# A change to a kernel

A Trainium2 kernel in raw Bass. Each change is traced through the code before it is run; then its result is given, and at the end why.

## The inputs

From the reference program:

~~~python
D_MODEL = 1024
BATCH = 1
SEQ = 256
DEPTH = 1
C_CONV = D_MODEL
K_CONV = 31
HEAD_DIM = 64
N_HEADS = D_MODEL // HEAD_DIM
N_KV_HEADS = N_HEADS // 8
GROUP = N_HEADS // N_KV_HEADS
WINDOW = 128
Q_BLOCK = 128
N_EXPERTS = 32
TOP_K = 4
D_FF = D_MODEL
SWIGLU_LIMIT = 7.0
SWIGLU_ALPHA = 1.702
MOE_BLOCK = 128
EPS = 1e-5
N_GLU = 2 * C_CONV
N_Q = N_HEADS * HEAD_DIM
N_KV = N_KV_HEADS * HEAD_DIM
N_GATE = 2 * D_MODEL
N_IN = N_GLU + N_Q + 2 * N_KV + N_GATE
kernel_name = "hybrid_conformer_swa_sink_alibi_moe"
_drawn_inputs = setup_inputs
def setup_inputs(seed: int = 0) -> dict:
    key = jax.random.key(seed)
    ks = jax.random.split(key, 26)
    f = jnp.float32
    nrm = lambda k, shape, s: jax.random.normal(k, shape, f) * s
    D, F, E = D_MODEL, D_FF, N_EXPERTS
    return {
        "x": nrm(ks[0], (BATCH, SEQ, D), 1.0),
        "g_mix": 1.0 + nrm(ks[1], (D,), 0.05),
        "w_in": nrm(ks[2], (D, N_IN), D ** -0.5),
        "b_in": nrm(ks[3], (N_IN,), 0.02),
        "conv_w": nrm(ks[4], (K_CONV, C_CONV), K_CONV ** -0.5),
        "conv_b": nrm(ks[5], (C_CONV,), 0.02),
        "conv_ln_g": 1.0 + nrm(ks[6], (C_CONV,), 0.05),
        "conv_ln_b": nrm(ks[7], (C_CONV,), 0.02),
        "w_conv_out": nrm(ks[8], (C_CONV, D), C_CONV ** -0.5),
        "b_conv_out": nrm(ks[9], (D,), 0.02),
        "attn_sinks": nrm(ks[10], (N_HEADS,), 0.5),
        "w_attn_out": nrm(ks[11], (N_Q, D), N_Q ** -0.5),
        "b_attn_out": nrm(ks[12], (D,), 0.02),
        "w_out": nrm(ks[13], (D, D), D ** -0.5),
        "g_ffn": 1.0 + nrm(ks[14], (D,), 0.05),
        "w_router": nrm(ks[15], (D, E), D ** -0.5),
        "b_router": nrm(ks[16], (E,), 0.01),
        "w_gate": nrm(ks[17], (E, D, F), D ** -0.5),
        "b_gate": nrm(ks[18], (E, F), 0.02),
        "w_up": nrm(ks[19], (E, D, F), D ** -0.5),
        "b_up": nrm(ks[20], (E, F), 0.02),
        "w_down": nrm(ks[21], (E, F, D), F ** -0.5),
        "b_down": nrm(ks[22], (E, D), 0.02),
        "g_final": 1.0 + nrm(ks[23], (D,), 0.05),
    }
def setup_inputs(seed=0):
    import zlib
    import numpy as np
    out = dict(_drawn_inputs(seed))
    spreads = {}
    factors = {'conv_ln_b': 3.074, 'b_gate': 6.501, 'b_up': 8.0, 'b_down': 6.139}
    for name, (base, spread) in spreads.items():
        noise = np.random.default_rng([zlib.crc32(name.encode()), seed]).standard_normal(out[name].shape)
        drawn = base * np.exp(spread * noise) if base else spread * noise
        out[name] = __import__('jax').numpy.asarray(drawn.astype(out[name].dtype))
    for name, factor in factors.items():
        out[name] = (out[name] * factor).astype(out[name].dtype)
    return out
~~~

## The kernel

This version passes the check below. Parts that the changes do not touch are left out, as marked.

~~~python
import concourse.bass as bass
from concourse import mybir
from contextlib import ExitStack
P = 128
D = 1024
T = 256
TT = T // P
C = D // P
KTAPS = 31
HD = 64
NH = 16
NE = 32
TOPK = 4
CAP = 64
EPS = 1e-5
LIMIT = 7.0
ALPHA = 1.702
SCALE = HD ** -0.5
SLOPES = [2.0 ** (-8.0 * (h + 1) / NH) for h in range(NH)]
NEG = -1e30
EXTRA = T * TOPK // CAP - 1
PASSES = T // CAP
NBLK = NE + EXTRA
SLOTS = 12
PIECE = 2048
COLS = PIECE // C
KPP = PIECE // D
N_GLU, N_Q, N_KV = 2 * D, D, 2 * 2 * HD
GLU_COLS = [off + COLS * i for i in range(D // COLS) for off in (0, D)]
IN_COLS = GLU_COLS + [N_GLU + COLS * i for i in range((N_Q + N_KV + 2 * D) // COLS)]
NZ = len(IN_COLS)
N_GLUP = len(GLU_COLS)
N_QP = N_Q // COLS
KV_PIECE = N_GLUP + N_QP
GATE0 = KV_PIECE + 1
NO = D // COLS
NW = D // (P * KPP)
# ... lines 38 to 40 left out
FRONT = WOUT0 + NW
MPE = 3 * NW
MORE = 8
MSLOTS = SLOTS + MORE
CYCLE = 5
assert CYCLE * MPE % MSLOTS == 0
VEC = {}
# ... lines 48 to 50 left out
    VEC[_name] = (_row, _n // P)
    _row += _n // P
VROWS = _row
def build(nc, t_in, out):
    f32, bf16, i32 = mybir.dt.float32, mybir.dt.bfloat16, mybir.dt.int32
    ALU = mybir.AluOpType
    ACT = mybir.ActivationFunctionType
    X = mybir.AxisListType.X
    ctx = ExitStack()
    with ctx:
        def sb(name, shape, dt=f32):
            return ctx.enter_context(nc.sbuf_tensor(name, shape, dt))
        def sem(name):
            return ctx.enter_context(nc.semaphore(name))
        ring = sb("ring", [P, SLOTS, PIECE])
        x = sb("x_tok", [P, TT, D])
        xh = sb("x_normed", [P, TT, D])
        hT = sb("hT", [P, C, T])
        u = sb("u_padded", [P, C, KTAPS - 1 + T])
        cv = sb("conv_out", [P, C, T])
        gates = sb("gates", [P, 2 * C, T])
        qT = sb("qT", [P, C, T])
        kpad = sb("kT_zero_padded", [P, 4, T])
        vT = sb("vT", [P, T])
        v = sb("v_tok", [P, TT, P])
        attn = sb("attention_work", [P, 9 * 4 * P])
        sc = attn[:, 0:6 * 4 * P].rearrange("p (b j s) -> p b j s", b=2, j=4)
        pt = attn[:, 6 * 4 * P:].rearrange("p (k s) -> p k s", k=3)
        vrows = attn[0:VROWS, 0:P]
        cw = attn[:, P:P + C * KTAPS].rearrange("p (c k) -> p c k", c=C)
        spare = sb("spare_piece", [P, PIECE])
        sigb = sb("glu_sigmoid", [P, 2, 2, T])
        vecs = sb("vectors", [P, VROWS])
        rows_d = sb("conv_w_rows_then_biases", [2 * NE, D])
        cwrows = rows_d[0:KTAPS, :]
        ident = sb("ident", [P, P])
        ident4 = sb("four_idents", [P, NE])
        ones = sb("ones", [P, P])
        ones_h = sb("ones_bf16", [P, P], bf16)
        before = sb("strictly_before", [P, P], bf16)
# ... lines 91 to 114 left out
        def over(t, off, *dims):
            flat = t[:].rearrange("p a b -> p (a b)") if len(t.shape) == 3 else t[:]
            n = 1
            for d in dims:
                n *= d
            ap = flat[:, off:off + n]
            if len(dims) == 2:
                ap = ap.rearrange("p (a b) -> p a b", a=dims[0])
            if len(dims) == 3:
                ap = ap.rearrange("p (a b c) -> p a b c", a=dims[0], b=dims[1])
            return ap
# ... lines 126 to 135 left out
        more = [spare[:], over(hT, 0, PIECE), over(u, 0, PIECE), attn[:, 0:PIECE], attn[:, PIECE:2 * PIECE],
                over(qT, 0, PIECE), over(gates, 0, PIECE), x[:].rearrange("p t d -> p (t d)")]
# ... lines 138 to 152 left out
        tab2 = over(gates, 1536, EXTRA, (PASSES - 1) * NE)
        rel = over(kpad, 0, PASSES - 1, NE)
        pos, blockno, eids, zero96, enum = (over(kpad, 96, 96), over(kpad, 192, EXTRA), over(kpad, 208, EXTRA),
                                            over(kpad, 224, 96), over(kpad, 320, NE))
        bank = [ctx.enter_context(nc.psum_tensor(f"bank{i}", [P, 512], f32)) for i in range(8)]
        Y = [[bank[2 * t + h] for h in range(2)] for t in range(TT)]
        A, B, G, DN = bank[4], bank[5], bank[6], bank[7]
        ROUTER_BANKS = ((0, 1), (2, 7))
        x_loaded = [sem(f"x_loaded{t}") for t in range(TT)]
        vecs_loaded, small_loaded, k_swapped = sem("vecs_loaded"), sem("small_loaded"), sem("k_swapped")
        bgu_loaded, bdown_loaded, gfin_loaded, out_stored = sem("bgu_loaded"), sem("bdown_loaded"), sem("gfin_loaded"), sem("out_stored")
        moe_full = [sem(f"moe_full{i}") for i in range(MSLOTS)]
        further_full = [sem(f"further_full{i}") for i in range(MPE)]
        slot_full = [sem(f"slot_full{i}") for i in range(SLOTS)]
        piece_done = sem("piece_done")
        consts = sem("consts")
        u_zero, u_ready = sem("u_zero"), sem("u_ready")
        squares, squares_dve, stds = sem("squares"), sem("squares_dve"), sem("stds")
        z_out, gates_on = sem("z_out"), sem("gates_on")
        ln_sq, ln_std, ln_sig = sem("ln_sq"), sem("ln_std"), sem("ln_sig")
        exps, pt_out, ot_out = sem("exps"), sem("pt_out"), sem("ot_out")
        vecsT, cwT, xTp = sem("vecsT"), sem("cwT"), sem("xTp")
        vtr, s_done, pt_done, pv_done, ln_mean, ln_var = (sem("vtr"), sem("s_done"), sem("pt_done"), sem("pv_done"),
                                                          sem("ln_mean"), sem("ln_var"))
        hfT_done, logit_done, rank_done = sem("hfT_done"), sem("logit_done"), sem("rank_done")
        dve = sem("dve_step")
        vecs_out, cw_out, xh_ready, hT_ready, v_out = sem("vecs_out"), sem("cw_out"), sem("xh_ready"), sem("hT_ready"), sem("v_out")
        taps = sem("taps")
        s_masked, p_ready = sem("s_masked"), sem("p_ready")
        ln_cen, ln_z, silu_ready, sums_ready = sem("ln_cen"), sem("ln_z"), sem("silu_ready"), sem("sums_ready")
        residual_done, k_zeroed = sem("residual_done"), sem("k_zeroed")
        mean_out, ident4_ready, parts_done, parts_out = sem("mean_out"), sem("ident4_ready"), sem("parts_done"), sem("parts_out")
        logits_out, x_added, bdown_used = sem("logits_out"), sem("x_added"), sem("bdown_used")
        y_out, mixed_ready, xnew_ready = sem("y_out"), sem("mixed_ready"), sem("xnew_ready")
        hfT_ready, le_ready, member_ready, weights_ready, wT_out = (sem("hfT_ready"), sem("le_ready"), sem("member_ready"),
                                                                sem("weights_ready"), sem("wT_out"))
        le_exp, rstd_ready, cnt_out = sem("le_exp"), sem("rstd_ready"), sem("cnt_out")
        n_ready, ov_ready, ov_step = sem("n_ready"), sem("ov_ready"), sem("ov_step")
        sel_ready, gathered, xg_out, xT_done, xT_ready = sem("sel_ready"), sem("gathered"), sem("xg_out"), sem("xT_done"), sem("xT_ready")
        selw_ready, swT_done, swT_out = sem("selw_ready"), sem("swT_done"), sem("swT_out")
        gmin_ready, sig_ready, act_steps, act_ready = sem("gmin_ready"), sem("sig_ready"), sem("act_steps"), sem("act_ready")
        actT_done, actT_out, yb_out = sem("actT_done"), sem("actT_out"), sem("yb_out")
        y_done, gain_on, ysum_ready, ysum_ready2 = sem("y_done"), sem("gain_on"), sem("ysum_ready"), sem("ysum_ready2")
        def vec(name, c, rows=slice(0, P)):
            return vecs[rows, VEC[name][0] + c:VEC[name][0] + c + 1]
        def by_cols(n):
            return ring[:, n % SLOTS, :].rearrange("p (c n) -> p c n", c=C)
        def by_rows(n):
            return ring[:, n % SLOTS, :].rearrange("p (k n) -> p k n", k=KPP)
        def arrived(eng, n, later=0):
            eng.wait_ge(slot_full[n % SLOTS], 16 * (n // SLOTS + 1) + 16 * later)
        def moe_slot(m):
            s = m % MSLOTS
            if s < SLOTS:
                return by_rows(FRONT + s)
            return more[s - SLOTS].rearrange("p (k n) -> p k n", k=KPP)
        def blocks(eng, run):
            for r in range(CYCLE):
                run(r, r, 0)
            with eng.Fori(1, NE // CYCLE) as cycle:
                for r in range(CYCLE):
                    run(cycle * CYCLE + r, r, cycle)
            for r in range(NE % CYCLE):
                run(NE // CYCLE * CYCLE + r, r, NE // CYCLE)
        block = ctx.enter_context(nc.Block())
        @block.sync
        def _(sp):
            for t in range(TT):
                sp.dma_start(x[:, t, :], t_in["x"][0, t * P:(t + 1) * P, :]).then_inc(x_loaded[t], 16)
            for name, (row, n) in VEC.items():
                sp.dma_start(vrows[row:row + n, :], t_in[name].rearrange("(c p) -> c p", p=P)).then_inc(vecs_loaded, 16)
            sp.dma_start(cwrows, t_in["conv_w"]).then_inc(vecs_loaded, 16)
            def fetch(n, dst, src):
                if n >= SLOTS:
                    sp.wait_ge(piece_done, n - SLOTS + 1)
                sp.dma_start(dst, src).then_inc(slot_full[n % SLOTS], 16)
            w_in = t_in["w_in"].rearrange("(c p) n -> p c n", p=P)
            for n, col in enumerate(IN_COLS):
                fetch(n, by_cols(n), w_in[:, :, col:col + COLS])
            for first, name in ((CONV0, "w_conv_out"), (ATTN0, "w_attn_out")):
                w = t_in[name].rearrange("(c p) n -> p c n", p=P)
                for i in range(NO):
                    fetch(first + i, by_cols(first + i), w[:, :, COLS * i:COLS * (i + 1)])
            w = t_in["w_out"].rearrange("(i k p) n -> i p k n", p=P, k=KPP)
            for i in range(NW):
                fetch(WOUT0 + i, by_rows(WOUT0 + i), w[i])
            def piece_of(e, j):
                w = t_in[("w_gate", "w_up", "w_down")[j // NW]].rearrange("e (i k p) n -> e i p k n", p=P, k=KPP)
                if isinstance(e, int):
                    return w[e, j % NW]
                return w[bass.ds(e, 1), j % NW].rearrange("a p k n -> p (a k) n")
            def load(m, e, j):
                sp.dma_start(moe_slot(m), piece_of(e, j)).then_inc(moe_full[m % MSLOTS], 16)
            def first_piece(m, free, value):
                sp.wait_ge(free, value)
                load(m, m // MPE, m % MPE)
            load(SLOTS, SLOTS // MPE, SLOTS % MPE)
# ... lines 250 to 259 left out
            first_piece(SLOTS + 6, piece_done, FRONT)
            sp.wait_ge(xh_ready, 2 * TT)
            first_piece(SLOTS + 7, x_added, 1)
            def expert_pieces(b, r, cycle):
                for j in range(MPE):
                    if isinstance(b, int) and b * MPE + j < MSLOTS:
                        continue
                    sp.wait_ge(piece_done, b * MPE + (FRONT + j - MSLOTS + 1))
                    load(r * MPE + j, b, j)
            blocks(sp, expert_pieces)
            sp.wait_ge(n_ready, 1)
            n_blocks = sp.value_load(nblk_i[0:1, 0:1], min_val=NE, max_val=NBLK)
            with sp.If(NE < n_blocks):
                sp.wait_ge(ov_ready, 1)
                sp.wait_ge(piece_done, FRONT + NE * MPE)
                with sp.Fori(NE, NBLK) as b:
                    with sp.If(b < n_blocks):
                        e = sp.value_load(eid_i[0:1, bass.ds(b - NE, 1)], min_val=0, max_val=NE - 1)
                        for j in range(MPE):
                            sp.wait_ge(piece_done, b * MPE + (FRONT + j - MPE + 1))
                            sp.dma_start(moe_slot(j), piece_of(e, j)).then_inc(further_full[j], 16)
            for t in range(TT):
                for h, half_ready in enumerate((ysum_ready, ysum_ready2)):
                    sp.wait_ge(half_ready, t + 1)
                    sp.dma_start(out[0, t * P:(t + 1) * P, h * 512:(h + 1) * 512],
                                 ysum[:, t, h * 512:(h + 1) * 512]).then_inc(out_stored, 16)
            sp.wait_ge(out_stored, 16 * 2 * TT)
        @block.gpsimd
        def _(pool):
            own = [0]
            def step(ins):
                own[0] += 1
                ins.then_inc(consts, 1)
                pool.wait_ge(consts, own[0])
            step(pool.memset(ident[:], 0.0))
            step(pool.affine_select(out=ident[:], in_=ident[:], compare_op=ALU.not_equal, fill=1.0, base=0,
                                    pattern=[[-1, P]], channel_multiplier=1))
            step(pool.memset(eps[:], EPS))
            assert own[0] == 3
            pool.memset(u[:, :, 0:KTAPS - 1], 0.0).then_inc(u_zero, 1)
            pool.memset(kpad[:], 0.0).then_inc(k_zeroed, 1)
            pool.dma_start(sinks[:], t_in["attn_sinks"].partition_broadcast(P)).then_inc(small_loaded, 16)
            pool.dma_start(brt[:], t_in["b_router"].partition_broadcast(P)).then_inc(small_loaded, 16)
            pool.dma_start(wrt[:], t_in["w_router"].rearrange("(c p) e -> p c e", p=P)).then_inc(small_loaded, 16)
            step(pool.memset(ones[:], 1.0))
            step(pool.memset(ones_h[:], 1.0))
            step(pool.memset(before[:], 1.0))
            step(pool.affine_select(out=before[:], in_=before[:], compare_op=ALU.is_gt, fill=0.0, base=0,
                                    pattern=[[1, P]], channel_multiplier=-1))
            step(pool.iota(ndist[:], pattern=[[1, 2 * P]], base=-P, channel_multiplier=-1,
                           allow_small_or_imprecise_dtypes=True))
            step(pool.affine_select(out=ndist[:], in_=ndist[:], compare_op=ALU.is_ge, fill=NEG, base=P,
                                    pattern=[[-1, 2 * P]], channel_multiplier=1))
            step(pool.affine_select(out=ndist[:], in_=ndist[:], compare_op=ALU.is_ge, fill=NEG, base=-1,
                                    pattern=[[1, 2 * P]], channel_multiplier=-1))
            step(pool.iota(iota[:], pattern=[[0, 2], [1, CAP]], base=1, channel_multiplier=0,
                           allow_small_or_imprecise_dtypes=True))
            for rows in (slice(0, NE), slice(NE, 2 * NE)):
                step(pool.iota(epart[rows, :], pattern=[[0, 1]], base=0, channel_multiplier=1,
                               allow_small_or_imprecise_dtypes=True))
            step(pool.memset(rank[:], 0.0))
            step(pool.memset(wts[:], 0.0))
            step(pool.memset(ehot[:], 0.0))
            for rows in (slice(0, NE), slice(NE, 2 * NE)):
                step(pool.affine_select(out=ehot[rows, 0:NE], in_=ehot[rows, 0:NE], compare_op=ALU.not_equal, fill=1.0,
                                        base=0, pattern=[[-1, NE]], channel_multiplier=1))
            pool.wait_ge(u_zero, 1)
            for i in range(N_GLUP // 2):
                pool.wait_ge(z_out, 2 * i + 2)
                pool.tensor_tensor(u[:, 2 * i:2 * i + 2, KTAPS - 1:], u[:, 2 * i:2 * i + 2, KTAPS - 1:],
                                   sigb[:, i % 2], ALU.mult).then_inc(u_ready, 1)
            pool.wait_ge(cwT, 1)
            pool.dma_start(bgate, t_in["b_gate"]).then_inc(bgu_loaded, 16)
            pool.dma_start(bup, t_in["b_up"]).then_inc(bgu_loaded, 16)
            pool.wait_ge(silu_ready, 1)
            pool.dma_start(bdown[0:NE, :], t_in["b_down"]).then_inc(bdown_loaded, 16)
            pool.wait_ge(bdown_used, 1)
            pool.dma_start(gfin, t_in["g_final"].partition_broadcast(P)).then_inc(gfin_loaded, 16)
        @block.scalar
        def _(act):
            act.wait_ge(consts, 3)
            act.preload_act_table(ACT.Sqrt)
            for t in range(TT):
                act.wait_ge(x_loaded[t], 16)
                act.activation(xh[:, t, :], x[:, t, :], ACT.Square, accum_out=ss[:, 0, t:t + 1]).then_inc(squares, 1)
                act.wait_ge(squares, t + 1)
                act.activation(std[:, 0, t:t + 1], ss[:, 0, t:t + 1], ACT.Sqrt, scale=1.0 / D, bias=eps[:, 0:1]).then_inc(stds, 1)
            act.wait_ge(vecs_out, 1)
            def evacuate(n, dst, func=ACT.Identity):
                act.wait_ge(piece_done, n + 1)
                for j in range(2):
                    last = act.activation(dst[j], bank[n % 3][:, j * T:(j + 1) * T], func,
                                          bias=vec("b_in", IN_COLS[n] // P + j))
                return last.then_inc(z_out, 1)
            for i in range(N_GLUP // 2):
                evacuate(2 * i, [u[:, 2 * i + j, KTAPS - 1:] for j in range(2)])
                if i >= 2:
                    act.wait_ge(u_ready, i - 1)
                act.wait_ge(piece_done, 2 * i + 2)
                for j in range(2):
                    last = act.activation(sigb[:, i % 2, j, :], bank[(2 * i + 1) % 3][:, j * T:(j + 1) * T], ACT.Sigmoid,
                                          bias=vec("b_in", IN_COLS[2 * i + 1] // P + j))
                last.then_inc(z_out, 1)
            for i in range(N_QP):
                evacuate(N_GLUP + i, [qT[:, 2 * i + j, :] for j in range(2)])
            act.wait_ge(k_zeroed, 1)
            act.wait_ge(piece_done, KV_PIECE + 1)
            for g in range(2):
                rows = slice(g * HD, (g + 1) * HD)
                act.activation(kpad[rows, 3 * g, :], bank[KV_PIECE % 3][rows, 0:T], ACT.Identity,
                               bias=vec("b_in", IN_COLS[KV_PIECE] // P, rows))
            act.activation(vT[:], bank[KV_PIECE % 3][:, T:2 * T], ACT.Identity,
                           bias=vec("b_in", IN_COLS[KV_PIECE] // P + 1)).then_inc(z_out, 1)
            act.wait_ge(z_out, KV_PIECE + 1)
            for g in range(2):
                act.dma_start(kpad[(1 - g) * HD:(2 - g) * HD, g + 1, :], kpad[g * HD:(g + 1) * HD, 3 * g, :]).then_inc(k_swapped, 16)
            def gate_piece(i):
                evacuate(GATE0 + i, [gates[:, 2 * i + j, :] for j in range(2)])
            def transposed_probs(q):
                if q >= 1:
                    act.wait_ge(pv_done, q)
                for k in range(3):
                    act.wait_ge(pt_done, 3 * q + k + 1)
                    act.activation(pt[:, k, :], bank[6 + k % 2][:], ACT.Copy).then_inc(pt_out, 1)
            def attention_out(q):
                act.wait_ge(pv_done, q + 1)
                for n in range(TT):
                    last = act.activation(oT[:, 2 * q:2 * q + 2, n * P:(n + 1) * P],
                                          bank[6 + n][:, 0:T].rearrange("p (c s) -> p c s", c=2), ACT.Copy)
                last.then_inc(ot_out, 1)
            def exponentials(q):
                act.wait_ge(s_masked, q + 1)
                for j in range(4):
                    for n, (lo, hi) in enumerate(((0, P), (P, 3 * P))):
                        act.activation(sc[:, q % 2, j, lo:hi], sc[:, q % 2, j, lo:hi], ACT.Exp, scale=SCALE,
                                       bias=sneg[:, q % 2, n, j:j + 1], accum_out=ssum[:, q % 2, n, j:j + 1])
                act.activation(ssnk[:, q % 2], ssnk[:, q % 2], ACT.Exp).then_inc(exps, 1)
# ... lines 397 to 410 left out
            act.wait_ge(ln_var, 1)
            act.activation(ln_stds, bank[3][:, 0:T], ACT.Sqrt, scale=1.0 / D, bias=eps[:, 0:1]).then_inc(ln_std, 1)
            attention_out(1)
            transposed_probs(2)
# ... lines 415 to 435 left out
            def copy_xg(k):
                act.wait_ge(gathered, k + 1)
                act.activation(xg, G[:], ACT.Copy).then_inc(xg_out, 1)
            def moe_block(b, then_gather=True):
                act.wait_ge(gmin_ready, b + 1)
                act.activation(sig, gmin, ACT.Sigmoid, scale=ALPHA).then_inc(sig_ready, 1)
                if then_gather:
                    act.wait_ge(act_steps, 2 * b + 1)
                    copy_xg(b + 1)
                act.wait_ge(actT_done, b + 1)
                act.activation(actT, A[:].rearrange("p (k h s) -> p k h s", k=4, h=2), ACT.Copy).then_inc(actT_out, 1)
                act.wait_ge(swT_done, b + 2)
                act.activation(swT, B[:, 0:T].rearrange("p (t s) -> p t s", t=TT), ACT.Copy).then_inc(swT_out, 1)
                act.wait_ge(piece_done, b * MPE + (FRONT + 3 * NW))
                act.activation(yb, DN[:], ACT.Copy).then_inc(yb_out, 1)
# ... lines 451 to 461 left out
            def half_scaled(t):
                act.wait_ge(rstd_ready, 2 + t)
                act.wait_ge(gain_on, 2 * t + 1)
                act.activation(ysum[:, t, 512:], ysum[:, t, 512:], ACT.Copy, scale=rstd[:, 0, t:t + 1]).then_inc(ysum_ready2, 1)
# ... lines 466 to 479 left out
        def _(dv):
            own = [0]
            def step(ins):
                own[0] += 1
                ins.then_inc(dve, 1)
                dv.wait_ge(dve, own[0])
            def normed_x(t):
                dv.wait_ge(stds, t + 1)
                step(dv.reciprocal(rstd[:, 0, t:t + 1], std[:, 0, t:t + 1]))
                dv.tensor_scalar(xh[:, t, :], x[:, t, :], rstd[:, 0, t:t + 1], None, ALU.mult).then_inc(xh_ready, 1)
            normed_x(0)
            normed_x(1)
# ... lines 492 to 495 left out
            for t in range(TT):
                for i in range(2):
                    dv.wait_ge(xTp, 2 * t + i + 1)
                    dv.tensor_tensor(hT[:, 4 * i:4 * i + 4, t * P:(t + 1) * P],
                                     bank[2 * t + i][:].rearrange("p (c s) -> p c s", c=4),
                                     vecs[:, g0 + 4 * i:g0 + 4 * i + 4].unsqueeze(2).to_broadcast([P, 4, P]),
                                     ALU.mult).then_inc(hT_ready, 1)
            dv.wait_ge(consts, 2)
            dv.reduce_sum(ident4[:], ident[:].rearrange("p (g e) -> p e g", e=NE), axis=X).then_inc(ident4_ready, 1)
            cb = VEC["conv_b"][0]
            dv.wait_ge(cwT, 1)
            dv.tensor_copy(cw, bank[7][:, 0:C * KTAPS].rearrange("p (c k) -> p c k", c=C)).then_inc(cw_out, 1)
            dv.wait_ge(small_loaded, 48)
            step(dv.tensor_scalar(sinks8[:], sinks[:], 1.0 / SCALE, None, ALU.mult))
            dv.wait_ge(cw_out, 1)
            with dv.Fori(0, C // 2) as i:
                dv.wait_ge(u_ready, i + 1)
                for k in range(KTAPS):
                    for j in range(2):
# ... lines 515 to 519 left out
                        else:
                            dv.wait_ge(taps, 2 * KTAPS * i + 2 * k + j - 1)
                            ins = dv.scalar_tensor_tensor(dst, src, w, dst, ALU.mult, ALU.add)
                        ins.then_inc(taps, 1)
            dv.wait_ge(taps, C * KTAPS)
            def mask_and_max(q):
                heads = slice(4 * q, 4 * q + 4)
                dv.wait_ge(s_done, q + 1)
                if q == 0:
                    dv.wait_ge(consts, 10)
                if q >= 2:
                    dv.wait_ge(pt_done, 3 * (q - 1))
                for j in range(4):
                    slope = SLOPES[4 * q + j] / SCALE
                    dv.scalar_tensor_tensor(sc[:, q % 2, j, 0:P], ndist[:, P:2 * P], slope,
                                            bank[3][:, j * P:(j + 1) * P], ALU.mult, ALU.add)
                    last = dv.scalar_tensor_tensor(sc[:, q % 2, j, P:3 * P], ndist[:], slope,
                                                   bank[4 + j // 2][:, (j % 2) * T:(j % 2 + 1) * T], ALU.mult, ALU.add)
                step(last)
                dv.reduce_max(smax[:, 0, :], sc[:, q % 2, :, 0:P], axis=X)
                step(dv.reduce_max(smax[:, 1, :], sc[:, q % 2, :, P:3 * P], axis=X))
                snk = sinks8[:, heads].unsqueeze(1).to_broadcast([P, 2, 4])
                step(dv.tensor_tensor(smax[:], smax[:], snk, ALU.max))
                step(dv.tensor_scalar(sneg[:, q % 2], smax[:], -SCALE, None, ALU.mult))
                snk = sinks[:, heads].unsqueeze(1).to_broadcast([P, 2, 4])
                dv.tensor_tensor(ssnk[:, q % 2], sneg[:, q % 2], snk, ALU.add).then_inc(s_masked, 1)
            def divide(q):
                dv.wait_ge(exps, q + 1)
                step(dv.tensor_tensor(ssum[:, q % 2], ssum[:, q % 2], ssnk[:, q % 2], ALU.add))
                step(dv.reciprocal(ssum[:, q % 2], ssum[:, q % 2]))
                for n, (lo, hi) in enumerate(((0, P), (P, 3 * P))):
                    last = dv.tensor_tensor(sc[:, q % 2, :, lo:hi], sc[:, q % 2, :, lo:hi],
                                            ssum[:, q % 2, n, :].unsqueeze(2).to_broadcast([P, 4, hi - lo]), ALU.mult)
                last.then_inc(p_ready, 1)
            def out_piece(k, i):
                n = (CONV0, ATTN0)[k] + i
                dv.wait_ge(piece_done, n + 1)
                dv.wait_ge(gates_on, 1)
                for j in range(2):
                    c = 2 * i + j
                    last = dv.scalar_tensor_tensor(gates[:, k * C + c, :], bank[n % 3][:, j * T:(j + 1) * T],
                                                   vec(("b_conv_out", "b_attn_out")[k], c), gates[:, k * C + c, :],
                                                   ALU.add, ALU.mult)
                last.then_inc(y_out, 1)
            def further_blocks():
                NP = PASSES - 1
                own = [0]
                def step(ins):
                    own[0] += 1
                    ins.then_inc(ov_step, 1)
                    dv.wait_ge(ov_step, own[0])
# ... lines 571 to 581 left out
                step(dv.tensor_tensor(tab, tab, ff.unsqueeze(1).to_broadcast([P, EXTRA, NP * NE]), ALU.mult))
                def picked(dst, values):
                    step(dv.tensor_tensor(tab2, tab, values.unsqueeze(1).to_broadcast([P, EXTRA, NP * NE]), ALU.mult))
                    step(dv.reduce_sum(dst, tab2, axis=X))
# ... lines 586 to 606 left out
            dv.wait_ge(ln_mean, 1)
            dv.tensor_scalar(ln_means, bank[3][:, 0:T], 1.0 / D, None, ALU.mult).then_inc(mean_out, 1)
            dv.wait_ge(mean_out, 1)
            dv.tensor_tensor(cen[:], cv[:], ln_means.unsqueeze(1).to_broadcast([P, C, T]), ALU.subtract).then_inc(ln_cen, 1)
            mask_and_max(1)
# ... lines 612 to 615 left out
            divide(2)
            dv.wait_ge(ln_std, 1)
            step(dv.reciprocal(ln_rstds, ln_stds))
            step(dv.tensor_tensor(cen[:], cen[:], ln_rstds.unsqueeze(1).to_broadcast([P, C, T]), ALU.mult))
# ... lines 620 to 622 left out
            dv.wait_ge(ln_sig, 1)
            dv.tensor_tensor(cen[:], cen[:], sq, ALU.mult).then_inc(silu_ready, 1)
            mask_and_max(3)
            out_piece(0, 0)
# ... lines 627 to 629 left out
            for i in range(NO):
                out_piece(1, i)
                dv.wait_ge(y_out, NO + i + 1)
                dv.tensor_tensor(gates[:, 2 * i:2 * i + 2, :], gates[:, 2 * i:2 * i + 2, :],
                                 gates[:, C + 2 * i:C + 2 * i + 2, :], ALU.add).then_inc(mixed_ready, 1)
            g1 = VEC["g_ffn"][0]
            for t in range(TT):
                for h in range(2):
                    if t == 0 or h == 0:
                        dv.wait_ge(residual_done, t + 1)
                    else:
                        dv.wait_ge(piece_done, FRONT)
# ... lines 642 to 644 left out
                for i in range(2):
                    dv.wait_ge(hfT_done, 2 * t + i + 1)
                    dv.tensor_tensor(hfT[:, 4 * i:4 * i + 4, t * P:(t + 1) * P],
                                     bank[ROUTER_BANKS[t][i]][:].rearrange("p (c s) -> p c s", c=4),
                                     vecs[:, g1 + 4 * i:g1 + 4 * i + 4].unsqueeze(2).to_broadcast([P, 4, P]),
                                     ALU.mult).then_inc(hfT_ready, 1)
                dv.wait_ge(parts_done, t + 1)
                dv.tensor_copy(logit_parts[:, t, :], bank[3][:, t * P:(t + 1) * P]).then_inc(parts_out, 1)
# ... lines 653 to 674 left out
            dv.tensor_copy(member_h[:], member).then_inc(member_ready, 1)
            dv.wait_ge(consts, 18)
            dv.wait_ge(rank_done, 1)
            step(dv.scalar_tensor_tensor(rank[:, :, 0:NE], bank[4][:, 0:TT * NE].rearrange("p (t e) -> p t e", t=TT), 1.0,
                                         member, ALU.add, ALU.mult))
            def select(b):
                if not isinstance(b, int) or b > 0:
                    dv.wait_ge(gathered, b)
                for t in range(TT):
                    last = dv.tensor_scalar(sel[:, t, :], iota[:, 0, :], rank[:, t, bass.ds(b, 1)], None, ALU.is_equal)
                last.then_inc(sel_ready, 1)
            def tokensT(b):
                dv.wait_ge(xT_done, b + 1)
                dv.tensor_scalar(bsel[0:2 * NE, :], ones[0:2 * NE, 0:CAP], ehot[:, bass.ds(b, 1)], None, ALU.mult)
                ge = vecs[:, g1:g1 + C].rearrange("p (h k) -> p k h", h=2).unsqueeze(3).to_broadcast([P, 4, 2, CAP])
                dv.tensor_tensor(xT, G[:].rearrange("p (k h s) -> p k h s", k=4, h=2), ge, ALU.mult).then_inc(xT_ready, 1)
            def moe_block(b, then_gather=True):
                if then_gather:
                    select(b + 1)
# ... lines 694 to 700 left out
                dv.wait_ge(sig_ready, b + 1)
                dv.tensor_tensor(gmin, gmin, sig, ALU.mult).then_inc(act_steps, 1)
                dv.wait_ge(piece_done, b * MPE + (FRONT + 2 * NW))
                dv.tensor_scalar(uclip, B[:], LIMIT, -LIMIT, ALU.min, ALU.max).then_inc(act_steps, 1)
                dv.wait_ge(act_steps, 2 * b + 2)
                dv.scalar_tensor_tensor(hidden, uclip, 1.0, gmin, ALU.add, ALU.mult).then_inc(act_ready, 1)
                if then_gather:
                    tokensT(b + 1)
# ... lines 709 to 714 left out
            dv.tensor_tensor(wts[:, :, 0:NE], le, quota[:, 2, :].unsqueeze(2).to_broadcast([P, TT, NE]),
                             ALU.mult).then_inc(weights_ready, 1)
            dv.wait_ge(cnt_out, 1)
            for k in range(1, PASSES):
                last = dv.tensor_scalar(flag[:, k - 1, :], cnt, float(CAP * k), None, ALU.is_gt)
            step(last)
            step(dv.reduce_sum(nblk_f[:, 0:1], flag.rearrange("p a b -> p (a b)"), axis=X))
            dv.tensor_scalar(nblk_i[:], nblk_f[:, 0:1], float(NE), None, ALU.add).then_inc(n_ready, 1)
            tokensT(0)
            dv.wait_ge(swT_done, 1)
# ... lines 725 to 737 left out
            for t in range(TT):
                dv.wait_ge(y_done, t + 1)
                for h in (1, 0):
                    if h == 0:
                        dv.wait_ge(squares, 2 * TT + 2 * t + 1)
                    cols = slice(h * 512, (h + 1) * 512)
                    dv.tensor_tensor(ysum[:, t, cols], Y[t][h][:], gfin[:, cols], ALU.mult).then_inc(gain_on, 1)
                dv.wait_ge(squares, 2 * TT + 2 * t + 2)
                dv.tensor_tensor(ss[:, 2, t:t + 1], ss[:, 2, t:t + 1], ss[:, 3, t:t + 1], ALU.add).then_inc(squares_dve, 1)
                dv.wait_ge(stds, TT + 2 + t)
                dv.reciprocal(rstd[:, 0, t:t + 1], std[:, 0, t:t + 1]).then_inc(rstd_ready, 1)
                dv.wait_ge(rstd_ready, 2 + t)
                dv.wait_ge(gain_on, 2 * t + 2)
                dv.tensor_scalar(ysum[:, t, 0:512], ysum[:, t, 0:512], rstd[:, 0, t:t + 1], None, ALU.mult).then_inc(ysum_ready, 1)
        @block.tensor
        def _(pe):
            pe.wait_ge(consts, 2)
            def to_columns(src, t, banks, ready, done):
                pe.wait_ge(ready, t + 1)
                for i in range(2):
                    for j in range(4):
                        c = 4 * i + j
                        last = pe.transpose(bank[banks[i]][:, j * P:(j + 1) * P], src[:, t, c * P:(c + 1) * P], ident[:])
                    last.then_inc(done, 1)
            to_columns(xh, 0, (0, 1), xh_ready, xTp)
            pe.wait_ge(vecs_loaded, 16 * (len(VEC) + 1))
            pe.transpose(bank[6][:, 0:VROWS], vrows, ident[0:VROWS, 0:VROWS]).then_inc(vecsT, 1)
            to_columns(xh, 1, (2, 3), xh_ready, xTp)
            for c in range(C):
                last = pe.transpose(bank[7][:, c * KTAPS:(c + 1) * KTAPS], cwrows[:, c * P:(c + 1) * P],
                                    ident[0:KTAPS, 0:KTAPS])
            last.then_inc(cwT, 1)
            pe.wait_ge(hT_ready, 4)
            def project(n, src):
                arrived(pe, n)
                if n >= 3:
                    m = n - 3
                    if m < NZ:
                        pe.wait_ge(z_out, m + 1)
                    else:
                        pe.wait_ge(y_out, m - NZ + 1)
                w = by_cols(n)
                for j in range(2):
                    for c in range(C):
                        last = pe.matmul(bank[n % 3][:, j * T:(j + 1) * T], w[:, c, j * P:(j + 1) * P], src[:, c, :],
                                         start=(c == 0), stop=(c == C - 1))
                last.then_inc(piece_done, 1)
            def scores(q):
                if q == 0:
                    pe.wait_ge(k_swapped, 32)
                else:
                    pe.wait_ge(s_masked, q)
                for n in (1, 0):
                    keys = slice(0, (n + 1) * P)
                    if n == 0 and q == 1:
                        pe.wait_ge(mean_out, 1)
                    if n == 0 and q == 3:
                        pe.wait_ge(ln_std, 1)
                    for j in range(2):
                        dst = bank[3][:, j * T:(j + 1) * T] if n == 0 else bank[4 + j][:]
                        last = pe.matmul(dst, qT[:, 2 * q + j, n * P:(n + 1) * P],
                                         kpad[:, q // 2 * 2:q // 2 * 2 + 2, keys], start=True, stop=True)
                last.then_inc(s_done, 1)
            def turn_probs(q):
                pe.wait_ge(p_ready, q + 1)
                if q >= 1:
                    pe.wait_ge(ot_out, q)
                for k in range(3):
                    if k == 2:
                        pe.wait_ge(pt_out, 3 * q + 1)
                    for j in range(4):
                        last = pe.transpose(bank[6 + k % 2][:, j * P:(j + 1) * P],
                                            sc[:, q % 2, j, k * P:(k + 1) * P], ident[:])
                    last.then_inc(pt_done, 1)
            def attend(q):
                pe.wait_ge(pt_out, 3 * q + 3)
                kv = slice(q // 2 * HD, (q // 2 + 1) * HD)
                for dst, keys, k, start, stop in ((6, 0, 0, True, True), (7, 0, 1, True, False), (7, 1, 2, False, True)):
                    for par in range(2):
                        probs = pt[:, k, :].rearrange("p (c two s) -> p c two s", c=2, two=2)[:, :, par, :]
                        last = pe.matmul(bank[dst][par * HD:(par + 1) * HD, 0:T], v[:, keys, kv], probs,
                                         start=start, stop=stop)
                last.then_inc(pv_done, 1)
            def sum_over_partitions(k, masked, done):
                pe.wait_ge(sums_ready, k + 1)
                pe.wait_ge(s_masked, masked)
                pe.matmul(bank[3][:, 0:T], ones[:], ln_sums, start=True, stop=True).then_inc(done, 1)
            for n in range(GATE0 + 1):
                project(n, hT)
            pe.wait_ge(z_out, GATE0)
            pe.wait_ge(vecs_out, 1)
            for t in range(TT):
                last = pe.transpose(bank[6][:, t * P:(t + 1) * P], vT[:, t * P:(t + 1) * P], ident[:])
            last.then_inc(vtr, 1)
            scores(0)
            for i in range(1, 5):
                project(GATE0 + i, hT)
            sum_over_partitions(0, 1, ln_mean)
            scores(1)
            pe.wait_ge(cw_out, 1)
            pe.wait_ge(v_out, 1)
            turn_probs(0)
            project(GATE0 + 5, hT)
            attend(0)
            scores(2)
# ... lines 843 to 860 left out
            def residual(t, i):
                arrived(pe, WOUT0 + i)
                pe.wait_ge(mixed_ready, i + 1)
                for h in range(2):
                    for k in range(KPP):
                        last = pe.matmul(bank[3 + 2 * t + h][:], gates[:, 2 * i + k, t * P:(t + 1) * P],
                                         by_rows(WOUT0 + i)[:, k, h * 512:(h + 1) * 512],
                                         start=(i == 0 and k == 0), stop=(i == NW - 1 and k == KPP - 1))
                    if t == 1 and h == 0 and i == NW - 1:
                        last.then_inc(residual_done, 1)
                return last
            def router_logits(t):
                pe.wait_ge(hfT_ready, 2 * t + 2)
                for c in range(C):
                    rows = slice(c % 4 * NE, (c % 4 + 1) * NE)
                    last = pe.matmul(bank[3][rows, t * P:(t + 1) * P], wrt[:, c, :], hfT[:, c, t * P:(t + 1) * P],
                                     start=(c < 4), stop=(c >= 4))
                last.then_inc(parts_done, 1)
            def sum_of_parts(t):
                pe.wait_ge(parts_out, t + 1)
                pe.wait_ge(ident4_ready, 1)
                pe.matmul(bank[3][:, T + t * NE:T + (t + 1) * NE], logit_parts[:, t, :], ident4[:],
                          start=True, stop=True).then_inc(logit_done, 1)
            def add_x(t, h):
                return pe.matmul(Y[t][h][:], ident[:], x[:, t, h * 512:(h + 1) * 512], start=True, stop=False)
            for i in range(NW):
                last = residual(0, i)
            last.then_inc(residual_done, 1)
            for i in range(NW):
                last = residual(1, i)
# ... lines 891 to 907 left out
            pe.matmul(bank[4][:, 2 * NE:3 * NE], ones_h[:], member_h[:, 0, :], start=True, stop=False)
            pe.matmul(bank[4][:, 2 * NE:3 * NE], ones_h[:], member_h[:, 1, :], start=False, stop=True).then_inc(rank_done, 1)
            def gather(k):
                pe.wait_ge(sel_ready, k + 1)
                for t in range(TT):
                    for h in range(2):
                        last = pe.matmul(G[h * CAP:(h + 1) * CAP, :], sel[:, t, :], xh[:, t, h * 512:(h + 1) * 512],
                                         start=(t == 0), stop=(t == TT - 1))
                last.then_inc(gathered, 1)
            def tokensT(k):
                pe.wait_ge(xg_out, k + 1)
                for i in range(4):
                    last = pe.transpose(G[:, i * P:(i + 1) * P], xg[:, i * P:(i + 1) * P], ident[:])
                last.then_inc(xT_done, 1)
            def scatter(ends=False):
                for t in range(TT):
                    for h in range(2):
                        rows = slice(h * CAP, (h + 1) * CAP)
                        last = pe.matmul(Y[t][h][:], swT[rows, t, :], yb[rows, :], start=False, stop=ends)
                    if ends:
                        last.then_inc(y_done, 1)
            def product(dst, first, piece, lhs, bias):
                for i in range(NW):
                    j = first + i
# ... lines 932 to 942 left out
            def start_y():
                pe.wait_ge(wT_out, 1)
                pe.wait_ge(bdown_loaded, 16)
                for t in range(TT):
                    for h in range(2):
                        last = pe.matmul(Y[t][h][:], wT[:, t * P:(t + 1) * P], bdown[0:NE, h * 512:(h + 1) * 512],
                                         start=False, stop=False)
                last.then_inc(bdown_used, 1)
            def piece_of_cycle(r, cycle):
                def piece(j):
                    m = r * MPE + j
                    pe.wait_ge(moe_full[m % MSLOTS], cycle * (16 * CYCLE * MPE // MSLOTS) + 16 * (m // MSLOTS + 1))
                    return moe_slot(m)
                return piece
            def piece_of_further(i):
                def piece(j):
                    pe.wait_ge(further_full[j], i * 16 + 16)
                    return moe_slot(j)
                return piece
# ... lines 962 to 1010 left out
_ORDER = ["x", "g_mix", "w_in", "b_in", "conv_w", "conv_b", "conv_ln_g", "conv_ln_b", "w_conv_out", "b_conv_out",
          "attn_sinks", "w_attn_out", "b_attn_out", "w_out", "g_ffn", "w_router", "b_router", "w_gate", "b_gate",
          "w_up", "b_up", "w_down", "b_down", "g_final"]
def kernel(**inputs):
# ... lines 1015 to 1019 left out
    for name in _ORDER:
        a = np.ascontiguousarray(inputs[name])
        arrays[f"in_{name}"] = a
        aps[name] = nc.dram_tensor(f"in_{name}", a.shape, mybir.dt.from_np(a.dtype), kind="ExternalInput").ap()
    out = nc.dram_tensor("out_y", (1, T, D), mybir.dt.float32, kind="ExternalOutput").ap()
# ... lines 1025 to 1028 left out
~~~

## The check

Each version is built for the chip and then run in the instruction-level simulator with its race detector on. The run must end, and the outputs must be finite and agree with the reference within bounds. A version can fail by a data race, a semaphore race, a deadlock, NaN or inf, wrong values, a read of memory that it has not written, or a refusal by the build. The simulator fills memory that was never written with NaN and refuses most reads of bytes that still belong to an earlier tile.

## Change 1, to the kernel above

~~~diff
--- before.py
+++ after.py
@@ -70,7 +70,7 @@
         cv = sb("conv_out", [P, C, T])
         gates = sb("gates", [P, 2 * C, T])
         qT = sb("qT", [P, C, T])
-        kpad = sb("kT_zero_padded", [P, 4, T])
+        kpad = sb("kT_twice", [P, 4, T])
         vT = sb("vT", [P, T])
         v = sb("v_tok", [P, TT, P])
         attn = sb("attention_work", [P, 9 * 4 * P])
@@ -165,7 +165,7 @@
         further_full = [sem(f"further_full{i}") for i in range(MPE)]
         slot_full = [sem(f"slot_full{i}") for i in range(SLOTS)]
         piece_done = sem("piece_done")
-        consts = sem("consts")
+        consts, cw_loaded = sem("consts"), sem("cw_loaded")
         u_zero, u_ready = sem("u_zero"), sem("u_ready")
         squares, squares_dve, stds = sem("squares"), sem("squares_dve"), sem("stds")
         z_out, gates_on = sem("z_out"), sem("gates_on")
@@ -180,7 +180,7 @@
         taps = sem("taps")
         s_masked, p_ready = sem("s_masked"), sem("p_ready")
         ln_cen, ln_z, silu_ready, sums_ready = sem("ln_cen"), sem("ln_z"), sem("silu_ready"), sem("sums_ready")
-        residual_done, k_zeroed = sem("residual_done"), sem("k_zeroed")
+        residual_done = sem("residual_done")
         mean_out, ident4_ready, parts_done, parts_out = sem("mean_out"), sem("ident4_ready"), sem("parts_done"), sem("parts_out")
         logits_out, x_added, bdown_used = sem("logits_out"), sem("x_added"), sem("bdown_used")
         y_out, mixed_ready, xnew_ready = sem("y_out"), sem("mixed_ready"), sem("xnew_ready")
@@ -219,9 +219,6 @@
         def _(sp):
             for t in range(TT):
                 sp.dma_start(x[:, t, :], t_in["x"][0, t * P:(t + 1) * P, :]).then_inc(x_loaded[t], 16)
-            for name, (row, n) in VEC.items():
-                sp.dma_start(vrows[row:row + n, :], t_in[name].rearrange("(c p) -> c p", p=P)).then_inc(vecs_loaded, 16)
-            sp.dma_start(cwrows, t_in["conv_w"]).then_inc(vecs_loaded, 16)
             def fetch(n, dst, src):
                 if n >= SLOTS:
                     sp.wait_ge(piece_done, n - SLOTS + 1)
@@ -297,7 +294,6 @@
             step(pool.memset(eps[:], EPS))
             assert own[0] == 3
             pool.memset(u[:, :, 0:KTAPS - 1], 0.0).then_inc(u_zero, 1)
-            pool.memset(kpad[:], 0.0).then_inc(k_zeroed, 1)
             pool.dma_start(sinks[:], t_in["attn_sinks"].partition_broadcast(P)).then_inc(small_loaded, 16)
             pool.dma_start(brt[:], t_in["b_router"].partition_broadcast(P)).then_inc(small_loaded, 16)
             pool.dma_start(wrt[:], t_in["w_router"].rearrange("(c p) e -> p c e", p=P)).then_inc(small_loaded, 16)
@@ -337,6 +333,10 @@
             pool.dma_start(gfin, t_in["g_final"].partition_broadcast(P)).then_inc(gfin_loaded, 16)
         @block.scalar
         def _(act):
+            for name, (row, n) in VEC.items():
+                act.dma_start(vrows[row:row + n, :], t_in[name].rearrange("(c p) -> c p", p=P)).then_inc(vecs_loaded, 16)
+            for lo, hi in ((0, 16), (16, KTAPS)):
+                act.dma_start(cwrows[lo:hi, :], t_in["conv_w"][lo:hi, :]).then_inc(cw_loaded, 16)
             act.wait_ge(consts, 3)
             act.preload_act_table(ACT.Sqrt)
             for t in range(TT):
@@ -362,17 +362,16 @@
                 last.then_inc(z_out, 1)
             for i in range(N_QP):
                 evacuate(N_GLUP + i, [qT[:, 2 * i + j, :] for j in range(2)])
-            act.wait_ge(k_zeroed, 1)
             act.wait_ge(piece_done, KV_PIECE + 1)
             for g in range(2):
                 rows = slice(g * HD, (g + 1) * HD)
-                act.activation(kpad[rows, 3 * g, :], bank[KV_PIECE % 3][rows, 0:T], ACT.Identity,
+                act.activation(kpad[rows, g, :], bank[KV_PIECE % 3][rows, 0:T], ACT.Identity,
                                bias=vec("b_in", IN_COLS[KV_PIECE] // P, rows))
             act.activation(vT[:], bank[KV_PIECE % 3][:, T:2 * T], ACT.Identity,
                            bias=vec("b_in", IN_COLS[KV_PIECE] // P + 1)).then_inc(z_out, 1)
             act.wait_ge(z_out, KV_PIECE + 1)
             for g in range(2):
-                act.dma_start(kpad[(1 - g) * HD:(2 - g) * HD, g + 1, :], kpad[g * HD:(g + 1) * HD, 3 * g, :]).then_inc(k_swapped, 16)
+                act.dma_start(kpad[(1 - g) * HD:(2 - g) * HD, g, :], kpad[g * HD:(g + 1) * HD, g, :]).then_inc(k_swapped, 16)
             def gate_piece(i):
                 evacuate(GATE0 + i, [gates[:, 2 * i + j, :] for j in range(2)])
             def transposed_probs(q):
@@ -534,7 +533,7 @@
                     dv.scalar_tensor_tensor(sc[:, q % 2, j, 0:P], ndist[:, P:2 * P], slope,
                                             bank[3][:, j * P:(j + 1) * P], ALU.mult, ALU.add)
                     last = dv.scalar_tensor_tensor(sc[:, q % 2, j, P:3 * P], ndist[:], slope,
-                                                   bank[4 + j // 2][:, (j % 2) * T:(j % 2 + 1) * T], ALU.mult, ALU.add)
+                                                   bank[4 + j % 2][:, (j // 2) * T:(j // 2 + 1) * T], ALU.mult, ALU.add)
                 step(last)
                 dv.reduce_max(smax[:, 0, :], sc[:, q % 2, :, 0:P], axis=X)
                 step(dv.reduce_max(smax[:, 1, :], sc[:, q % 2, :, P:3 * P], axis=X))
@@ -760,13 +759,9 @@
                         last = pe.transpose(bank[banks[i]][:, j * P:(j + 1) * P], src[:, t, c * P:(c + 1) * P], ident[:])
                     last.then_inc(done, 1)
             to_columns(xh, 0, (0, 1), xh_ready, xTp)
-            pe.wait_ge(vecs_loaded, 16 * (len(VEC) + 1))
+            pe.wait_ge(vecs_loaded, 16 * len(VEC))
             pe.transpose(bank[6][:, 0:VROWS], vrows, ident[0:VROWS, 0:VROWS]).then_inc(vecsT, 1)
             to_columns(xh, 1, (2, 3), xh_ready, xTp)
-            for c in range(C):
-                last = pe.transpose(bank[7][:, c * KTAPS:(c + 1) * KTAPS], cwrows[:, c * P:(c + 1) * P],
-                                    ident[0:KTAPS, 0:KTAPS])
-            last.then_inc(cwT, 1)
             pe.wait_ge(hT_ready, 4)
             def project(n, src):
                 arrived(pe, n)
@@ -787,16 +782,15 @@
                     pe.wait_ge(k_swapped, 32)
                 else:
                     pe.wait_ge(s_masked, q)
-                for n in (1, 0):
-                    keys = slice(0, (n + 1) * P)
-                    if n == 0 and q == 1:
-                        pe.wait_ge(mean_out, 1)
-                    if n == 0 and q == 3:
-                        pe.wait_ge(ln_std, 1)
-                    for j in range(2):
-                        dst = bank[3][:, j * T:(j + 1) * T] if n == 0 else bank[4 + j][:]
-                        last = pe.matmul(dst, qT[:, 2 * q + j, n * P:(n + 1) * P],
-                                         kpad[:, q // 2 * 2:q // 2 * 2 + 2, keys], start=True, stop=True)
+                if q == 1:
+                    pe.wait_ge(mean_out, 1)
+                if q == 3:
+                    pe.wait_ge(ln_std, 1)
+                for r, n, j in ((0, 1, 0), (1, 0, 0), (1, 0, 1), (0, 1, 1), (1, 1, 0), (0, 0, 0), (1, 1, 1), (0, 0, 1)):
+                    rows = slice(r * HD, (r + 1) * HD)
+                    dst = bank[4 + r][:, j * T:(j + 1) * T] if n == 1 else bank[3][:, (2 * j + r) * P:(2 * j + r + 1) * P]
+                    last = pe.matmul(dst, qT[rows, 2 * q + j, n * P:(n + 1) * P], kpad[rows, q // 2, 0:(n + 1) * P],
+                                     start=True, stop=True)
                 last.then_inc(s_done, 1)
             def turn_probs(q):
                 pe.wait_ge(p_ready, q + 1)
@@ -822,7 +816,15 @@
                 pe.wait_ge(sums_ready, k + 1)
                 pe.wait_ge(s_masked, masked)
                 pe.matmul(bank[3][:, 0:T], ones[:], ln_sums, start=True, stop=True).then_inc(done, 1)
-            for n in range(GATE0 + 1):
+            def conv_taps():
+                pe.wait_ge(cw_loaded, 32)
+                for c in range(C):
+                    last = pe.transpose(bank[7][:, c * KTAPS:(c + 1) * KTAPS], cwrows[:, c * P:(c + 1) * P],
+                                        ident[0:KTAPS, 0:KTAPS])
+                last.then_inc(cwT, 1)
+            project(0, hT)
+            conv_taps()
+            for n in range(1, GATE0 + 1):
                 project(n, hT)
             pe.wait_ge(z_out, GATE0)
             pe.wait_ge(vecs_out, 1)
~~~

### Trace

1. Hunks in order.
 - `kpad` is renamed `"kT_twice"`, with the same shape [P, 4, T].
 - Semaphore `cw_loaded` is added and `k_zeroed` removed.
 - SP loses the `vrows` and `cwrows` DMAs. Pool loses `pool.memset(kpad[:], 0.0)`.
 - ACT gains the `vrows` DMAs (`vecs_loaded`) and two `cwrows` DMAs (rows 0:16 and 16:31, `cw_loaded`).
 - ACT drops the `k_zeroed` wait, writes `kpad[rows, g, :]`, and copies each half to the other rows of the same slot g.
 - DVE's mask reads `bank[4 + j % 2]` at column `(j // 2) * T`.
 - PE waits `16 * len(VEC)` for the vectors. The conv-weight transposes (bank 7, `cwT`) move behind `project(0)`.
 - `scores` becomes eight matmuls of K=64 into banks 3, 4 and 5, with its waits hoisted.

2. Moved loads. Is anything read before it lands? `vrows` is read by one PE transpose after `pe.wait_ge(vecs_loaded, 16 * len(VEC))`. `len(VEC)` DMAs each add 16, so the threshold is the exact total and no partial count can meet it. `cwrows` is read after `pe.wait_ge(cw_loaded, 32)`, and two DMAs give 32. Rows 0:16 and 16:31 cover all 31 taps without overlap. ACT issues these DMAs before any wait, so they depend on nothing. The old total of `len(VEC) + 1` appears in no other printed line. Both are plain copies, which the Trainium skill's "DMA: Bandwidth & Descriptors" allows from ACT.

3. Do later writers of those bytes still follow the reads? Pool loads `bgate` and `bup` after `pool.wait_ge(cwT, 1)`, which the last conv transpose increments; `rows_d` is named for both contents. DVE writes `cw` at attn columns 128 to 375, while `vrows` has columns 0 to 127, so these are disjoint. Score writes into `sc` from column 0 come after `taps` reaches its total and after `s_done`. `s_done` is on PE behind the `vrows` transpose, and PE also waited for `vecs_out`.

4. Does moving `cwT` form a cycle? PE now needs `hT_ready` 4, slot 0 and `cw_loaded` 32 before `cwT`. DVE gives all four `hT_ready` increments before `dv.wait_ge(cwT, 1)`. Slot 0's DMA has n = 0 < SLOTS, so it has no wait. ACT's first evacuation needs `piece_done` 1, given by `project(0)`, and `vecs_out`, whose source transpose stays early on PE. Pool reaches its `cwT` wait only after four products needing `z_out` 2, 4, 6 and 8. PE passes `conv_taps` first, since `cw_loaded` needs no Pool work. No cycle.

5. Bank 7 with the later transposes. They fill 8 * 31 = 248 columns. Their reader is DVE's copy, which gives `cw_out`. The next printed writer of bank 7 is `turn_probs(0)` with k = 1, preceded by `pe.wait_ge(cw_out, 1)`. `project` uses only banks 0 to 2. The bank-7 rewrite remains ordered.

6. New key layout. For g = 0 ACT writes `kpad[0:64, 0]`; for g = 1, `kpad[64:128, 1]`. After `z_out` reaches KV_PIECE+1 the DMAs write `kpad[64:128, 0]` from `kpad[0:64, 0]` and `kpad[0:64, 1]` from `kpad[64:128, 1]`. The sources and destinations of the two DMAs are four distinct quarters, so they cannot race. PE waits `k_swapped` 32, the total of both. Slots 0 and 1 then have all 128 rows written with the key head matching the slot.

7. Is any unwritten part of `kpad` read now that the memset is gone? `scores` reads `kpad[rows, q // 2, 0:(n + 1) * P]`, with q // 2 in {0, 1}: written. The aliases `rel`, `pos`, `blockno`, `eids`, `zero96` and `enum` lie in columns 0 to 351, within slots 0 and 1 (0 to 511). Might `zero96` at 224:320 have relied on the memset? In the old layout ACT filled slot 0 rows 0:64 with keys, so those bytes were not zero there either and need their own write. The lines of `further_blocks` that write these are partly left out. No printed line reads slots 2 or 3 under the name `kpad`.

8. Removed wait `k_zeroed`. It ordered ACT's writes after the memset, which no longer exists. The remaining ACT wait is `piece_done` for the bank. Pool's `consts` numbering is unchanged, since the memset was not a `step`, so the waits at 2, 3, 10 and 18 keep their meaning.

9. Head mapping. With r the row half and j the chunk, the relative head is 2j+r. The matmul for r=0, n=1, j=0 is head 0: bank 4 columns 0:256. DVE j=0 reads bank 4 columns 0:256. Head 1 (r=1, j=0): bank 5 0:256; DVE reads `bank[4+1]`, column 0. Head 2 (r=0, j=1): bank 4 256:512; DVE reads bank 4, T:2T. Head 3: bank 5 256:512, matching. For n=0 column `(2j+r)*P` equals DVE's `j*P` with head as index. The eight tuples cover every (r, n, j) once. q = 0, 1 are heads 0 to 7 with key slot 0, and q = 2, 3 use slot 1: GROUP = 8 holds.

10. Numbers and legality. The old product used a zero half, so contracting 64 rows gives the same sum. `qT[rows]` and `kpad[rows]` start together at 0 or 64, agreeing with the tile-position rule. The moving widths are 256 and 128, and each output stays in one bank. Every matmul is a whole group with `start=True`, so cleared bits in bank 3 cost nothing: no partial sum is open there.

11. Two row tiles now write bank 3. The skill's PSUM page warns that different row tiles must not write one bank at once. Issue order: #1 r0 bank 4, #2 r1 bank 3, #3 r1 bank 3, #4 r0 bank 4, #5 r1 bank 5, #6 r0 bank 3, #7 r1 bank 5, #8 r0 bank 3. Can #3 and #6 overlap? Row group 0 must stream #1 and #4 (256 + 256 columns) before #6, while row group 1 has 128 + 128 by the end of #3. Also #5 sits on row group 1 behind #3 and starts no later than #6, since matmuls start in program order. So #6 overlaps with #5 or #7 (bank 5), not #3. Other neighbours: #1/#2 are banks 4/3, #3/#4 3/4, #4/#5 4/5, #7/#8 5/3. No simultaneous pair shares a bank. The spacing between #3 and #6 rests on timing, not on a semaphore.

12. Does `s_done` on #8 cover #7, which is longer and on another row tile? The skill's TensorE page states that matmuls complete in program order and a single increment on the last one is sound across tiles. Covered.

13. Hoisted waits. q=1 waits for `mean_out`, which DVE gives before `mask_and_max(1)` and after its wait for `ln_mean`, issued before `scores(1)`. q=3 waits for `ln_std`. Both waits formerly stood inside the same `scores` call, before its only increment, so no signal is delayed that another engine could need. Reuse of banks 3 to 5 is guarded by `s_masked` q.

14. Weighing. Layout, counts and mapping all close. The riskiest new access is the r=0 write of bank 3 at #6 after the r=1 writes; the tuple order closes it, putting #4 and #5 between them. A residual risk is a stricter view of row tiles sharing a bank, which would be B. The forecast is a pass.

Verdict before the run: it passes the check (chance of passing: 80 in 100).

### Result

The version failed with a data race.

~~~text
PsumBankConflict: PSUM bank conflict (core 0): PE WRITE(bank3) and the earlier PE WRITE(bank3) both use PSUM bank 3, partitions 0-31, and nothing orders them: the earlier instruction is PE instruction #254 and engine PE is only synchronized with PE instructions through #233. PSUM collision: two Tensor Engine matmuls from different row tiles (stationary operands at SBUF partitions 64 and 0, tiling mode 64x128) write the same PSUM bank quadrant (partitions 0-127 and 0-127) without ordering. The PE array runs different row tiles of one tiling mode concurrently; on trn2 this is NRT error 1004 (PSUM_COLLISION) at 4 or more fp32 columns per matmul and silently wrong sums at 1-2 columns.
Prior Instruction I-2985 :  PE Matmult out=[dt.float32@bank3_set+384:[[512, 128], [1, 128]]] in=[dt.float32@kT_twice_set+65536:[[1024, 64], [1, 128]], dt.float32@qT_set+131328:[[2048, 64], [1, 128]]] start_tensor_calc=True stop_tensor_calc=True tile_size=(64, 128) tile_position=(64, 0) 
Current Instruction I-2988 :  PE Matmult out=[dt.float32@bank3_set:[[512, 128], [1, 128]]] in=[dt.float32@kT_twice_set:[[1024, 64], [1, 128]], dt.float32@qT_set:[[2048, 64], [1, 128]]] start_tensor_calc=True stop_tensor_calc=True tile_size=(64, 128) tile_position=(0, 0) 
~~~

## Trying a fix

Step 11 names this pair, #3 and #6, but wrongly lets timing separate them. The earlier write, I-2985 (PE instruction #254), starts at `bank3` column 384, with operands from partition 64: tuple (1, 0, 1). The current one, I-2988, starts at column 0 with operands from partition 0: (0, 0, 0). PE is synchronized only through #233, so issue order alone separates two row tiles in one bank. The `for r, n, j` line set this off. The eight outputs need 4 * 256 + 4 * 128 = 1536 columns, exactly banks 3 to 5, so bank 3 must be shared. With this layout a repair needs a completion wait or an explicit drain between the halves; counting (1, 0, 1) also covers (1, 0, 0), because matmuls complete in order. In `scatter`, each row half h has its own bank `Y[t][h]`.

~~~diff
--- before.py
+++ after.py
@@ -181,5 +181,5 @@
         s_masked, p_ready = sem("s_masked"), sem("p_ready")
         ln_cen, ln_z, silu_ready, sums_ready = sem("ln_cen"), sem("ln_z"), sem("silu_ready"), sem("sums_ready")
-        residual_done = sem("residual_done")
+        residual_done, row1_done = sem("residual_done"), sem("row1_done")
         mean_out, ident4_ready, parts_done, parts_out = sem("mean_out"), sem("ident4_ready"), sem("parts_done"), sem("parts_out")
         logits_out, x_added, bdown_used = sem("logits_out"), sem("x_added"), sem("bdown_used")
@@ -789,7 +789,11 @@
                 for r, n, j in ((0, 1, 0), (1, 0, 0), (1, 0, 1), (0, 1, 1), (1, 1, 0), (0, 0, 0), (1, 1, 1), (0, 0, 1)):
                     rows = slice(r * HD, (r + 1) * HD)
+                    if r == 0 and n == 0:
+                        pe.wait_ge(row1_done, q + 1)
                     dst = bank[4 + r][:, j * T:(j + 1) * T] if n == 1 else bank[3][:, (2 * j + r) * P:(2 * j + r + 1) * P]
                     last = pe.matmul(dst, qT[rows, 2 * q + j, n * P:(n + 1) * P], kpad[rows, q // 2, 0:(n + 1) * P],
                                      start=True, stop=True)
+                    if r == 1 and n == 0 and j == 1:
+                        last.then_inc(row1_done, 1)
                 last.then_inc(s_done, 1)
             def turn_probs(q):
~~~

Each `scores(q)` increments `row1_done` once, at its third matmul, and waits for q + 1 before the sixth and eighth, so both r = 0 writes of bank 3 follow both r = 1 writes. The increment precedes its wait on PE, so no cycle arises. The next call's r = 1 writes follow `s_masked`, behind `s_done`. The remaining risk is a second fault in the moved loads or in the key layout's left-out users; it weighs little. Chance of passing: 88 in 100.

The patched version passed the check.

The run confirms that a completion wait ends the conflict; the patched version was not run on a chip. The patch cures the fault: it gives up only the freedom to issue the last three matmuls of each `scores` call before the third completes. The wait before the eighth repeats one already met. "bank 3 must be shared" is too strong: within banks 3 to 5 some bank must be, and the kernel chooses bank 3. The completion wait or an explicit drain is needed only while two row tiles write one bank.

## Why change 1 failed

The message states the rule that step 11 cites: different row tiles of one tiling mode must not write one bank × quadrant at once, and software must order them. Disjoint columns do not help. Before the change every score matmul used all 128 rows, so there was only one row tile.

At 128 columns per matmul, a real overlap gives error 1004 on a chip. Whether these two overlap there is not settled.

The trace in hindsight. Step 11 cited the rule and then closed on column counts: "The spacing between #3 and #6 rests on timing, not on a semaphore." It assumed that intervening matmuls count as ordering. The printed loop over `(r, n, j)` holds no `wait_ge`, and `s_done` comes only after the last tuple, so the missing order was visible; the patched version adds it inside that loop. Step 14 called this only a "stricter view" and ranked it as residual. Its "the tuple order closes it" and step 11's "No simultaneous pair shares a bank" are unproved: the tuple order is only issue order.

Step 12 used in-order completion properly for `s_done`, but that fact does not keep writes of two row tiles from being concurrent.

Step 13's last sentence holds only from q = 1 on, together with the waits that the step names. At q = 0 the branch waits for `k_swapped`, and the earlier wait for `hT_ready` 4 guards bank 3.

To carry over. When a change splits full-height matmuls into row tiles by slicing operands at different start partitions, list the PSUM bank of every output and require a completion wait or an explicit drain between writes of different row tiles of one tiling mode to one bank × quadrant; matmuls issued in between are neither.
